# A change to a kernel

A Trainium2 kernel in raw Bass. Each change is traced through the code before it is run; then its result is given, and at the end why.

## The inputs

From the reference program:

~~~python
D_MODEL = 1024
BATCH = 1
SEQ = 256
DEPTH = 1
CHUNK = 64
D_MIX = D_MODEL
N_GROUPS = 4
GROUP_W = D_MIX // N_GROUPS
HEAD_DIM = 64
FOX_HEADS = GROUP_W // HEAD_DIM
FOX_DH = HEAD_DIM
Q_BLOCK = 128
FOX_BIAS_INIT = 2.0
GDN_HEADS = GROUP_W // HEAD_DIM
GDN_DK = HEAD_DIM
GDN_DV = HEAD_DIM
GDN_CONV = 4
HG_HEADS = GROUP_W // HEAD_DIM
HG_DK = HEAD_DIM
HG_DV = HEAD_DIM
HG_KW = HG_HEADS * HG_DK
GLA_HEADS = GROUP_W // HEAD_DIM
GLA_DV = HEAD_DIM
GLA_DK = HEAD_DIM // 2
GLA_KW = GLA_HEADS * GLA_DK
GLA_RANK = 16
GLA_NORM = 16.0
LA_BLOCK = 16
D_FF = ((8 * D_MODEL // 3 + 255) // 256) * 256
FFN_CONV = 3
EPS = 1e-6
IN_SIZES = (
    3 * GROUP_W, FOX_HEADS,
    3 * GROUP_W, GDN_HEADS, GDN_HEADS, GROUP_W,
    HG_KW, HG_KW, GROUP_W, GROUP_W,
    2 * GLA_KW, GROUP_W, GLA_RANK, GROUP_W,
)
IN_COLS = sum(IN_SIZES)
DEPTH_2 = 2
N_A_LAYERS = DEPTH_2 // 2
N_B_LAYERS = DEPTH_2 - N_A_LAYERS
CONV_WIDTH = 3
N_HEADS = 8
HEAD_DIM_2 = D_MODEL // (2 * N_HEADS)
def setup_inputs(seed=0):
    out = dict(first_inputs(seed))
    for name, value in second_inputs(seed + 1).items():
        if name != "x":
            out[name + "_2"] = value
    return out
def setup_inputs(seed=0):
    import zlib
    import numpy as np
    out = dict(_drawn_inputs(seed))
    spreads = {}
    factors = {'fox_b_f': 67.952, 'gla_b_gk': 3.324, 'ffn_conv_b': 2.87, 'g_pre_ple_2': 4.64}
    for name, (base, spread) in spreads.items():
        noise = np.random.default_rng([zlib.crc32(name.encode()), seed]).standard_normal(out[name].shape)
        drawn = base * np.exp(spread * noise) if base else spread * noise
        out[name] = jnp.asarray(drawn.astype(out[name].dtype))
    for name, factor in factors.items():
        out[name] = (out[name] * factor).astype(out[name].dtype)
    return out
~~~

## The kernel

This version passes the check below. Parts that the changes do not touch are left out, as marked.

~~~python
import math
from contextlib import ExitStack
import numpy as np
import concourse.bass as bass
from concourse import mybir
F = mybir.dt.float32
R = mybir.dt.float32r
I32 = mybir.dt.int32
ALU = mybir.AluOpType
ACT = mybir.ActivationFunctionType
AX = mybir.AxisListType.X
P = 128
TOK = 256
# ... lines 14 to 44 left out
MASKS = ("e1", "e2", "e4", "e8", "e16", "e32", "e64", "after", "tri", "ones", "tri_again",
# ... lines 46 to 64 left out
T_PARTS = 5
# ... lines 66 to 91 left out
def build(nc, weights, small_in, x_in, masks_in, ident_in, channel_in, row_in, w_gk_in, p_in, table_in,
          onehot_in, flip_in, last_gain_in, out):
    bias_dram = nc.dram_tensor("bias_by_distance", (N_HEADS, N_DIST), F, kind="Internal").ap()
    with ExitStack() as ctx:
        sems = {}
        def sem(name):
            if name not in sems:
                sems[name] = ctx.enter_context(nc.semaphore(name))
            return sems[name]
# ... lines 101 to 118 left out
        ones = sb("ones", [P, P])
# ... lines 120 to 125 left out
        arena_store = sb("arena", [P, ARENA])
        arena = {"at": 0, "n": 0}
# ... lines 128 to 201 left out
        sq4 = xn.rearrange("p t n -> p (t n)").rearrange("p (b n) -> p b n", b=4)
# ... lines 203 to 227 left out
        sum_y = place([P, 512])
# ... lines 229 to 302 left out
        def y_square(q, i):
            return sum(SQUARES_OF_POST[:q]) + i
        def y_sum(q, i=1):
            return sum(SUMS_OF_POST[:q]) + i
# ... lines 307 to 313 left out
        def _(sp):
# ... lines 315 to 322 left out
            for half, done in enumerate((sem("half_loaded"), raw_loaded[2])):
                part = slice(half * BLK // 2, (half + 1) * BLK // 2)
                sp.dma_start(raw[:, 2, part], weights[1][:, part]).then_inc(done, 16)
# ... lines 326 to 350 left out
        def _(pool):
            own, count = sem("pool_own"), [0]
            def link(ins):
                count[0] += 1
                ins.then_inc(own, 1)
                pool.wait_ge(own, count[0])
            pool.memset(eps[:, :], EPS).then_inc(once("eps_set")[0], 1)
            pool.memset(ones[:, :], 1.0).then_inc(once("ones_set")[0], 1)
# ... lines 359 to 361 left out
            link(pool.memset(table, NEG))
# ... lines 363 to 375 left out
        def _(pe):
# ... lines 377 to 415 left out
                last.then_inc(block_used, 1)
            def add(o, lhs, rhs, start=False, stop=False):
                return pe.matmul(o, lhs, rhs, start=start, stop=stop, skip_group_check=True)
            def columns_by_chunk(p, n0, banks, operand):
                a_hi, a_lo = operand
                for k in range(KC):
                    for lo in range(2):
                        pe.wait_ge(lo_chunk if lo else hi_chunk, chunk_at(p, k))
                        for j, bank in enumerate(banks):
                            slot = (n0 + j) % RING
                            if k == 0 and lo == 0:
                                block_ready(n0 + j)
                            for f in range(2):
                                at = k * 256 + f * P
                                o = PS[:, bank, f * TOK:(f + 1) * TOK]
                                if lo:
                                    last = add(o, w_hi[:, slot, at:at + P], a_lo[:, k, :], False, k == KC - 1)
                                    if k == KC - 1 and f == 1:
                                        last.then_inc(block_used, 1)
                                else:
                                    add(o, w_hi[:, slot, at:at + P], a_hi[:, k, :], k == 0 and f == 0)
                                    add(o, w_lo[:, slot, at:at + P], a_hi[:, k, :])
            def columns_by_part(n0, bank, low_last, middle, chunks=None):
                slot = n0 % RING
                def part(w, lo, first=False, last=False):
                    for f in range(2):
                        o = PS[:, bank, f * TOK:(f + 1) * TOK]
                        for k in range(KC):
                            if chunks is not None and f == 0:
                                pe.wait_ge(lo_chunk if lo else hi_chunk, chunks + k)
                            at = k * 256 + f * P
                            ins = add(o, w[:, slot, at:at + P], h_lo[:, k, :] if lo else h_hi[:, k, :],
                                      first and f == 0 and k == 0, last and k == KC - 1)
                    return ins
                pe.wait_ge(hi_ready, n0 + 1)
                part(w_hi, False, first=True)
                if low_last:
                    pe.wait_ge(lo_ready, n0 + 1)
                    part(w_lo, False)
                    middle()
                    part(w_hi, True, last=True).then_inc(block_used, 1)
                else:
                    part(w_hi, True)
                    middle()
                    pe.wait_ge(lo_ready, n0 + 1)
                    part(w_lo, False, last=True).then_inc(block_used, 1)
            def channel_rows(n0, slot, operand, k0, first, final, bank_of=lambda c: c // 2, signal=True, at_chunk=None,
                             order=range(KC), signals=(1, 3, 5)):
                block_ready(n0)
                a_hi, a_lo = operand
                for c in order:
                    if at_chunk:
                        at_chunk(c)
                    o = PS[:, bank_of(c), (c % 2) * TOK:(c % 2 + 1) * TOK]
                    for kk in range(2):
                        at = kk * D + c * P
                        ws_hi, ws_lo = w_hi[:, slot, at:at + P], w_lo[:, slot, at:at + P]
                        add(o, ws_hi, a_hi[:, k0 + kk, :], first and kk == 0 and c % 2 == 0)
                        add(o, ws_hi, a_lo[:, k0 + kk, :])
                        last = add(o, ws_lo, a_hi[:, k0 + kk, :], False, final and kk == 1)
                    if final and signal and c in signals:
                        last.then_inc(bank_summed, 1)
                last.then_inc(block_used, 1)
            def last_rows(n, operand, q):
                def other_half(c):
                    if c in (5, 7):
                        pe.wait_ge(sem("y_squares"), y_square(q, 4 if c == 5 else 3))
                channel_rows(n, n % RING, operand, 6, False, True, at_chunk=other_half, order=LAST_ORDER,
                             signals=(1, 3, 6, 4, 5))
            def keep_busy(n, bank):
                for _ in range(n):
                    add(PS[:, bank, :], zeros_r[:, 0:P], zeros_r[:, :], True, True)
            def mean_of_x(p, bank, total, by_token=False):
                if p == 0:
                    pe.wait_ge(*once("zeros"))
                pe.wait_ge(sem("x_sum"), p + 1)
                last = add(PS[:, bank, 0:TOK], ones[:, :], total[:, 0:TOK], True, True)
                if by_token:
                    for t in range(TT):
                        last = add(PS[:, bank, TOK + 2 * t:TOK + 2 * t + 2], total[:, t * P:(t + 1) * P], ones[:, 0:2], False, True)
# ... lines 496 to 504 stand in the diff
                    return
                add(o, ones[:, :], sum_y[:, TOK:512])
                pe.wait_ge(sem("y_squares"), y_square(q, 4))
                add(o, ones[:, :], sq4[:, 3, 0:TOK])
                pe.wait_ge(sem("y_squares"), y_square(q, 5))
                add(o, ones[:, :], sq4[:, 3, TOK:512], False, True).then_inc(sem("y_ms"), 1)
            def mean_of_products(q):
                pe.wait_ge(sem("x_rstd"), 5)
                o = PS[:, 7, 0:TOK]
                chunk = lambda c: sq4[:, c // 2, (c % 2) * TOK:(c % 2 + 1) * TOK]
                for c in range(KC):
                    pe.wait_ge(sem("y_squares"), y_square(q, c // 2 + 1 if c < 6 else c - 2))
                    last = add(o, ones[:, :], chunk(c), c == 0, c == KC - 1)
                last.then_inc(sem("y_ms"), 1)
            def last_layer(p, q):
                def token_major(slot, operand, k0, b, bank, first, final, high=True, low=True):
                    t, half = divmod(b, 2)
                    tok = slice(t * P, (t + 1) * P)
                    o = PS[:, bank, :]
                    for kk in range(2):
                        at = slice(kk * D + half * 512, kk * D + (half + 1) * 512)
                        hi, lo = (a[:, k0 + kk, tok] for a in operand)
                        if high:
                            add(o, hi, w_hi[:, slot, at], first and kk == 0)
                            last = add(o, lo, w_hi[:, slot, at])
                        if low:
                            last = add(o, hi, w_lo[:, slot, at], False, final and kk == 1)
                    return last
                n = STEP["ple_proj1"]
                block_ready(n)
                for b in range(4):
                    if b == 3:
                        pe.wait_ge(sem("y_rstd"), q + 1)
                    last = token_major(n % RING, (p_hi, p_lo), 0, b, 4 + b, True, True)
                last.then_inc(block_used, 1)
                n = STEP["ple_gate1"]
                gate = lambda j, b: token_major((n + j) % RING, operand_of(p + 1), 2 * j, b, b, j == 0, j == 3)
                for j in range(2):
                    pe.wait_ge(hi_chunk, chunk_at(p + 1, 2 * j + 1))
                    pe.wait_ge(lo_chunk, chunk_at(p + 1, 2 * j + 1))
                    block_ready(n + j)
                    for b in range(4):
                        if j == 0:
                            pe.wait_ge(sem("y_scaled"), T_PARTS * q + 2 + b)
                        last = gate(j, b)
                    last.then_inc(block_used, 1)
                def mean_by_token():
                    pe.wait_ge(sem("x_sum"), p + 2)
                    pe.wait_ge(sem("proj_copied"), 2)
                    for t in range(TT):
                        last = add(PS[:, 4, 2 * t:2 * t + 2], sum_x[:, t * P:(t + 1) * P], ones[:, 0:2], t == 0, True)
                    last.then_inc(sem("x_ms"), 1)
                def turn_x(b):
                    t, half = divmod(b, 2)
                    for c in range(4):
                        last = pe.transpose(PS[:, 4 + b, c * P:(c + 1) * P], x[:, 4 * half + c, t * P:(t + 1) * P], ident[:, :])
                    last.then_inc(sem("mixed_turned"), 1)
                for k in (2 * 2 + 1, KC - 1):
                    pe.wait_ge(hi_chunk, chunk_at(p + 1, k))
                    pe.wait_ge(lo_chunk, chunk_at(p + 1, k))
                pe.wait_ge(hi_ready, n + 3)
                for b in range(2):
                    token_major((n + 2) % RING, operand_of(p + 1), 4, b, b, False, False, low=False)
                pe.wait_ge(lo_ready, n + 3)
                for b in range(2):
                    token_major((n + 2) % RING, operand_of(p + 1), 4, b, b, False, False, high=False)
                mean_by_token()
                block_ready(n + 3)
                gate(3, 0).then_inc(bank_summed, 1)
                gate(3, 1).then_inc(bank_summed, 1)
                pe.wait_ge(sem("x_rstd"), p + 2)
                pe.wait_ge(sem("proj_copied"), 5)
                for b in range(4):
                    turn_x(b)
                gate(2, 2)
                gate(3, 2).then_inc(bank_summed, 1)
                gate(2, 3)
                gate(3, 3).then_inc(bank_summed, 1)
            def turn_mixed(banks):
                for t in range(TT):
                    for j in [2 * b + j for b in banks for j in range(2)]:
                        at = (j % 2) * TOK + t * P
                        last = pe.transpose(PS[:, 4 + j // 2, at:at + P], xn[:, t, j * P:(j + 1) * P], ident[:, :])
                        if t == TT - 1 and j % 2:
# ... lines 589 to 1108 left out
            def heads_mean(j):
# ... lines 1110 to 1112 left out
                mm(PS[:, mean_bank[j], :], ones[:, :], sq4[:, j, :]).then_inc(sem("head_ms"), 1)
# ... lines 1114 to 1154 left out
        def _(act):
# ... lines 1156 to 1159 left out
            def link(ins):
                mark(ins)
                act.wait_ge(own, count[0])
# ... lines 1163 to 1170 left out
            def prepare(p):
                hi = operand_of(p)[0]
                for b in range(4):
# ... lines 1174 to 1179 left out
                    act.activation(sq4[:, b, :], flat(x[:, 2 * b:2 * b + 2, :]), ACT.Square).then_inc(sem("x_squares"), 1)
            def first_chunks():
                for b in range(4):
# ... lines 1183 to 1193 left out
                    act.activation(sq4[:, b, :], flat(x[:, 2 * b:2 * b + 2, :]), ACT.Square).then_inc(sem("x_squares"), 1)
# ... lines 1195 to 1213 left out
            def squares_of_y(u, q, n_used):
                def square(b, half=slice(0, 512)):
                    act.activation(sq4[:, b, half], PS[:, b, half], ACT.Square).then_inc(sem("y_squares"), 1)
# ... lines 1217 to 1233 left out
            def rstd_y(q):
                act.wait_ge(sem("y_ms"), q + 1)
                link(act.activation(r_y, PS[:, 7, 0:TOK], ACT.Ln, scale=1.0 / D, bias=eps[:, :]))
# ... lines 1237 to 1263 left out
            def gates():
# ... lines 1265 to 1271 left out
                link(act.activation(gate_l, gate_z, ACT.Abs))
                link(act.activation(gate_l, gate_l, ACT.Exp, scale=-1.0))
# ... lines 1274 to 1288 left out
            def log_sigmoid(dst, k):
                s = sq[:, (k - 1) * 512:(k - 1) * 512 + dst.shape[1] * dst.shape[2]].rearrange("p (t n) -> p t n", t=TT)
                link(act.activation(s, dst, ACT.Abs))
                link(act.activation(s, s, ACT.Exp, scale=-1.0))
# ... lines 1293 to 1309 left out
            def rstd16(ready, done, scale, n=16):
                act.wait_ge(*once(ready))
                s = stat[:, 8:8 + n]
                link(act.activation(s, s, ACT.Ln, scale=scale, bias=eps[:, :]))
                act.activation(s, s, ACT.Exp, scale=-0.5).then_inc(once(done)[0], 1)
# ... lines 1315 to 1352 left out
            def heads_rstd(k):
                act.wait_ge(sem("group_sums"), k + 1)
                s = stat[:, 8:24]
                link(act.activation(s, s, ACT.Ln, scale=1.0 / DH, bias=eps[:, :]))
# ... lines 1357 to 1597 left out
            def ffn_and_ple(layer, p, q):
# ... lines 1599 to 1621 left out
                done = sem("gate_sigmoid")
                z = (s_gate, hidden, y_gate, y_up)
                for part in range(5):
                    act.wait_ge(sem("ple_z"), 5 * layer + part + 1)
                    v = flat(z[part]) if part < 3 else z[3][:, part - 3, :]
                    act.activation(v, v, ACT.Sigmoid).then_inc(done, 1)
# ... lines 1628 to 1634 left out
            def last_products(q):
# ... lines 1636 to 1640 left out
                def square(b):
                    act.wait_ge(sem("ple_product"), 5 + b + 1)
                    act.activation(sq4[:, b, :], by_quarter[:, b, :], ACT.Square, accum_out=sum_of_squares[:, b:b + 1]) \
                        .then_inc(sem("y_squares"), 1)
                def rstd(t):
                    act.wait_ge(sem("y_squares"), y_square(q, 2 * t + 2))
                    act.wait_ge(sem("y_sum"), y_sum(q, t + 1))
                    r = norm_r[:, t:t + 1]
                    link(act.activation(r, sum_of_squares[:, 2 * t + 1:2 * t + 2], ACT.Ln, scale=1.0 / D, bias=norm_bias[:, t:t + 1]))
# ... lines 1650 to 1662 left out
            def product_squares(layer, q, part):
                act.wait_ge(sem("ple_product"), 5 * layer + part + 1)
                at, n = (512 * part, 512) if part < 3 else (1536 + 256 * (part - 3), 256)
                act.activation(sq4.rearrange("p b n -> p (b n)")[:, at:at + n], flat(prod)[:, at:at + n], ACT.Square) \
                    .then_inc(sem("y_squares"), 1)
# ... lines 1668 to 1694 left out
            def head_squares(j):
                act.wait_ge(sem("heads_out"), j + 1)
                act.activation(sq4[:, j, :], PS[:, (2, 2, 5, 4)[j], :], ACT.Square).then_inc(sem("head_squares"), 1)
            def head_rstd(j):
                act.wait_ge(sem("head_ms"), j + 1)
                s = sq4[:, j, :]
                link(act.activation(s, PS[:, (3, 3, 6, 7)[j], :], ACT.Ln, scale=1.0 / P, bias=eps[:, :]))
# ... lines 1702 to 1766 left out
        def _(dve):
            own, count = sem("dve_own"), [0]
# ... lines 1769 to 1773 left out
            def link(ins):
                mark(ins)
                settle()
# ... lines 1777 to 1792 left out
            def sum_of_x(p, dst):
                dve.wait_ge(sem("x_squares"), 4 * p + 2)
                link(tt(dst, sq4[:, 0, :], sq4[:, 1, :], ALU.add))
                dve.wait_ge(sem("x_squares"), 4 * p + 3)
                link(tt(dst, dst, sq4[:, 2, :], ALU.add))
                dve.wait_ge(sem("x_squares"), 4 * p + 4)
                mark(tt(dst, dst, sq4[:, 3, :], ALU.add))
# ... lines 1800 to 1832 left out
            def sigmoid_rest(v):
                link(ts(v, v, 1.0, None, ALU.add))
# ... lines 1835 to 1864 left out
            def gk_logs():
# ... lines 1866 to 1868 left out
                link(stt(la[:, :, 2, :], la[:, :, 2, :], 0.0, s, ALU.min, ALU.subtract))
# ... lines 1870 to 1902 left out
            def gdn_norms():
                dve.wait_ge(*once("gdn_rstd"))
                link(ts(stat[:, 8:16], stat[:, 8:16], DH ** -0.5, None, ALU.mult))
# ... lines 1906 to 1932 left out
            def gdn_first_inverse():
                dve.wait_ge(sem("m_ready"), 1)
                dve.wait_ge(*once("decay_turned"))
                link(tt(inv, m_gd, units(packed(6), 8), ALU.mult))
                tt(inv, units(packed(-1), 8), inv, ALU.subtract).then_inc(sem("inv_ready"), 1)
            def gdn_first_turned():
# ... lines 1939 to 1942 left out
                link(tt(inv_t, mt_gd, units(packed(0), 8), ALU.mult))
# ... lines 1944 to 1983 left out
            def fox_and_gdn_norm():
# ... lines 1985 to 1987 left out
                link(tt(v, v, s, ALU.mult))
# ... lines 1989 to 2030 left out
            def fox_scale():
                dve.wait_ge(*once("fox_rstd"))
                st = stat[:, 8:24].rearrange("p (t s h) -> p t s h", t=TT, s=2)
                link(ts(st[:, :, 0, :], st[:, :, 0, :], DH ** -0.5, None, ALU.mult))
# ... lines 2035 to 2043 left out
            def fox_out(r):
                dve.wait_ge(sem("fox_probs"), 4 * (r + 1))
                sums = stat[:, 32:40].rearrange("p (t h) -> p t h", t=TT)[:, :, 2 * r:2 * r + 2]
                link(dve.reciprocal(sums, sums))
# ... lines 2048 to 2054 left out
            def la_keys():
# ... lines 2056 to 2059 left out
                link(stt(z, z, 0.0, s, ALU.max, ALU.add))
# ... lines 2061 to 2206 left out
                    dve.wait_ge(bank_summed, bank_sum(u, c // 2 + 1))
                else:
                    dve.wait_ge(block_used, n_used)
            def add_residual(u, n_used):
                def update(c):
                    chunk_done(u, c, n_used)
                    tt(x[:, c, :], x[:, c, :], PS[:, c // 2, (c % 2) * TOK:(c % 2 + 1) * TOK], ALU.add).then_inc(x_chunk, 1)
                update(0)
                update(1)
                chunk_lo(u + 1, 0)
                update(2)
                update(3)
                chunk_lo(u + 1, 1)
                ahead(n_used - 1)
                chunk_lo(u + 1, 2)
                update(4)
                update(5)
                chunk_lo(u + 1, 3)
                update(6)
                update(7)
                for c in range(4, KC):
                    chunk_lo(u + 1, c)
                sum_of_x(u + 1, sum_x)
            def add_post(u, q, y, banks_first=False, between=None):
                scaled, done = sem("y_scaled"), [T_PARTS * q]
                dve.wait_ge(sem("y_rstd"), q + 1)
                def scale(b, half=None):
                    if half is None:
                        tt(y_scaled[b], y(b), units(r_y, 2), ALU.mult).then_inc(scaled, 1)
                    else:
                        tt(y_scaled[b][:, half, :], y(b)[:, half, :], r_y, ALU.mult).then_inc(scaled, 1)
                def update(c):
                    dve.wait_ge(scaled, T_PARTS * q + (c + 1 if c < 2 else c // 2 + 2))
                    stt(x[:, c, :], y_scaled[c // 2][:, c % 2, :], ch("post", KC * q + c), x[:, c, :], ALU.mult, ALU.add) \
                        .then_inc(x_chunk, 1)
                lo = (lambda c: chunk_lo(u + 1, c)) if u < 7 else (lambda c: None)
                scale(0, 0)
                if u + 1 in (3, 5, 6):
                    dve.wait_ge(scaled, T_PARTS * q + 1)
                    hi = operand_of(u + 1)[0]
                    stt(hi[:, 0, :], y_scaled[0][:, 0, :], first_gain, first_x, ALU.mult, ALU.add).then_inc(hi_chunk, 1)
                update(0)
                scale(0, 1)
                if not banks_first:
                    dve.wait_ge(x_chunk, KC * u + 1)
                    lo(0)
                update(1)
                scale(1)
                if banks_first:
                    scale(2)
                    lo(0)
                lo(1) if banks_first else update(2)
                scale(3) if banks_first else lo(1)
                if banks_first:
                    update(2)
                update(3)
                if between is not None:
                    ahead(between)
                if not banks_first:
                    scale(2)
                lo(2)
                if banks_first:
                    lo(3)
                update(4)
                if not banks_first:
                    lo(3)
                update(5)
                if not banks_first:
                    scale(3)
                lo(4)
                update(6)
                lo(5)
                update(7)
                lo(6)
                lo(7)
                if u < 7:
                    sum_of_x(u + 1, sum_x)
            def sum_of_y(q):
                done = sem("y_sum")
                if q in (0, 3):
# ... lines 2287 to 2299 stand in the diff
                dve.wait_ge(sem("y_squares"), y_square(q, 3))
                tt(sum_y, sum_y, sq4[:, 2, :], ALU.add).then_inc(done, 1)
            add_residual(0, STEP["mix_out"] + 4)
            def older_taps(y, src, col, ready):
                for c in range(2):
                    stt(y[:, c, 1:TOK], src[:, c, 0:TOK - 1], channel[:, bass.ds(col(1) + c, 1)], y[:, c, 1:TOK],
                        ALU.mult, ALU.add).then_inc(ready[0], 1)
                dve.wait_ge(ready[0], ready[1])
                for c in range(2):
                    ins = stt(y[:, c, 2:TOK], src[:, c, 0:TOK - 2], channel[:, bass.ds(col(0) + c, 1)], y[:, c, 2:TOK],
                              ALU.mult, ALU.add)
                return ins
            def ffn(f, p):
                n0 = STEP[f"ffn{f}"]
                conv = PC[f"ffn_conv{f}"]
                def split_of(n_base, step, i):
                    split(n_base + step * i, n_base % RING)
                def read(z, bank, done, q, n_used):
                    dve.wait_ge(block_used, n_used)
                    tt(z, pair(bank), units(r_x[:, 0:TOK], 2), ALU.mult).then_inc(done, 1)
                    dve.wait_ge(done, q + (PAIRS * f + 1))
                def read_wide(z, bank, done, q, n_used, copied):
                    dve.wait_ge(block_used, n_used)
                    dve.wait_ge(sem("low_copied"), copied)
                    tt(z, PS[:, bank:bank + 2, 0:TOK], low, ALU.add).then_inc(sem("parts_added"), 1)
                    dve.wait_ge(sem("parts_added"), copied)
                    tt(z, z, units(r_x[:, 0:TOK], 2), ALU.mult).then_inc(done, 1)
                    dve.wait_ge(done, q + (PAIRS * f + 1))
                def gate(q):
                    dve.wait_ge(sem("gate_last_tap"), q + (PAIRS * f + 1))
                    older_taps(y_gate, z_gate, lambda tap: 2 * q + (conv + tap * 2 * FT),
                               (sem("first_taps"), 4 * q + (4 * PAIRS * f + 2))).then_inc(sem("gate_convolved"), 1)
                def up(q):
                    dve.wait_ge(sem("up_last_tap"), q + (PAIRS * f + 1))
                    older_taps(y_up, z_up, lambda tap: 2 * q + (conv + tap * 2 * FT + FT),
                               (sem("first_taps"), 4 * q + (4 * PAIRS * f + 4))).then_inc(sem("up_convolved"), 1)
                    dve.wait_ge(sem("up_convolved"), q + (PAIRS * f + 1))
                    dve.wait_ge(sem("gate_silu"), q + (PAIRS * f + 1))
                    tt(hidden, s_gate, y_up, ALU.mult).then_inc(sem("hidden_ready"), 1)
                def hid_part(q, odd):
                    dve.wait_ge(sem("hidden_hi"), q + (PAIRS * f + 1))
                    tt(hid[odd][1], hidden, hid[odd][0].bitcast(F), ALU.subtract).then_inc(sem("hidden_split"), 1)
                def triple(q, n_base, step, i, odd):
                    read_wide(z_gate, 4, sem("gate_read"), q, n_base + 1 + step * i, 2 * q + (low_base(f) - 4))
                    split_of(n_base + 3, step, i)
                    gate(q)
                    read_wide(z_up, 6, sem("up_read"), q, n_base + 2 + step * i, 2 * q + (low_base(f) - 3))
                    split_of(n_base + 4, step, i)
                    up(q)
                    split_of(n_base + 5, step, i)
                    hid_part(q, odd)
                ahead(n0)
                fold_sum(sum_x)
                ahead(n0 + 1)
                dve.wait_ge(sem("x_rstd"), p + 1)
                read(z_gate, 4, sem("gate_read"), 0, n0 + 1)
                ahead(n0 + 2)
                gate(0)
                read(z_up, 5, sem("up_read"), 0, n0 + 2)
                ahead(n0 + 3)
                up(0)
                read(z_gate, 6, sem("gate_read"), 1, n0 + 3)
                ahead(n0 + 4)
                hid_part(0, 0)
                gate(1)
                read(z_up, 7, sem("up_read"), 1, n0 + 4)
                ahead(n0 + 5)
                up(1)
                read_wide(z_gate, 4, sem("gate_read"), 2, n0 + 5, low_base(f) + 1)
                hid_part(1, 1)
                if f:
                    dve.wait_ge(sem("p_hi"), f)
                    tt(p_lo, p_tok, p_hi.bitcast(F), ALU.subtract).then_inc(sem("p_split"), 1)
                gate(2)
                ahead(n0 + 6)
                read(z_up, 6, sem("up_read"), 2, n0 + 6)
                up(2)
                ahead(n0 + 7)
                hid_part(2, 0)
                with dve.Fori(1, 5) as i:
# ... lines 2380 to 2389 left out
            for i in range(4):
# ... lines 2391 to 2419 left out
                if i == 0:
                    link(tt(z_gate, pair(SC_BANKS[0][2]), units(r_x[:, 0:TOK], 2), ALU.mult))
                else:
                    add_parts(z_gate, SC_BANKS[i][2], n + 3, WIDE + 3 * i)
                    link(tt(z_gate, z_gate, units(r_x[:, 0:TOK], 2), ALU.mult))
# ... lines 2425 to 2477 left out
            def last_products(z, q):
# ... lines 2479 to 2485 left out
                def bias(t):
                    dve.wait_ge(sem("y_squares"), y_square(q, 2 * t + 1))
                    ts(norm_bias[:, t:t + 1], sum_of_squares[:, 2 * t:2 * t + 1], 1.0 / D, EPS, ALU.mult, ALU.add) \
                        .then_inc(sem("y_sum"), 1)
# ... lines 2490 to 2517 left out
            def lambda_sums():
                lv4 = rows("lambda", 256).rearrange("p (a b d) -> p a b d", a=2, b=2)
                lj = lg1[0].rearrange("p a n -> p (a n)")[:, 0:P].rearrange("p (a d) -> p a d", a=2)
                link(tt(lj, lv4[:, :, 0, :], lv4[:, :, 1, :], ALU.mult))
                dve.tensor_reduce(lam[:, 0:2], lj, AX, ALU.add).then_inc(sem("lambda_sums"), 1)
            def lambda_minus():
                dve.wait_ge(*once("lambda_exps"))
                link(tt(lam[:, 2:3], lam[:, 1:2], lam[:, 0:1], ALU.subtract))
                link(ts(lam[:, 3:4], lam[:, 2:3], -LAMBDA_INIT, None, ALU.add))
# ... lines 2527 to 2549 left out
            def combine(h):
# ... lines 2551 to 2554 left out
                link(dve.reciprocal(a[:, 8:12], a[:, 4:8]))
# ... lines 2556 to 2563 left out
            def head_norm(j):
                dve.wait_ge(sem("head_rstd"), j + 1)
                stt(q_t[:, 2 * j:2 * j + 2, :], pair((2, 2, 5, 4)[j]), 1.0 - LAMBDA_INIT,
                    sq4[:, j, :].rearrange("p (c n) -> p c n", c=2), ALU.mult, ALU.mult).then_inc(sem("heads_normed"), 1)
# ... lines 2568 to 2675 left out
def mask_table():
# ... lines 2677 to 2679 left out
    one = {"tri": r <= c, "ones": r >= 0 * c, "after": r > c, "blk_tri": same & (r <= c), "blk_after": same & (r > c),
# ... lines 2681 to 2728 left out
~~~

## The check

Each version is built for the chip and then run in the instruction-level simulator with its race detector on. The run must end, and the outputs must be finite and agree with the reference within bounds. A version can fail by a data race, a semaphore race, a deadlock, NaN or inf, wrong values, a read of memory that it has not written, or a refusal by the build. The simulator fills memory that was never written with NaN and refuses most reads of bytes that still belong to an earlier tile. The race detector takes semaphore waits and drains, with what follows from them, as order. Queue order serves between TensorE's matmuls and transposes, except in the row-tile case below; on another engine it does not order a compute instruction's write after an earlier compute instruction's read, whatever the distance. It also counts as data races, when nothing orders them, two engines on one PSUM bank and 32-partition quadrant, reads included; two matmuls from different row tiles of one tiling mode into one bank and quadrant; and two Pool instructions in which different Q7 cores both read or both write the same 16 partitions, the cores being counted from each operand's start partition. A wait on an engine's compute instruction covers its earlier compute instructions. Most reads of SBUF or PSUM bytes last written under another tensor's name are refused, padding included.

## Change 1, to the kernel above

~~~diff
--- before.py
+++ after.py
@@ -496,9 +496,11 @@
                 last.then_inc(sem("x_ms"), 1)
             def mean_of_y(q):
                 o = PS[:, 7, 0:TOK]
-                pe.wait_ge(sem("y_sum"), y_sum(q))
-                add(o, ones[:, :], sum_y[:, 0:TOK], True)
                 if q in (0, 3):
+                    pe.wait_ge(sem("y_squares"), y_square(q, 5))
+                    add(o, ones[:, :], sq4[:, 2, TOK:512], True)
+                    pe.wait_ge(sem("y_sum"), y_sum(q))
+                    add(o, ones[:, :], sum_y[:, 0:TOK])
                     pe.wait_ge(sem("y_squares"), y_square(q, 6))
                     add(o, ones[:, :], sq4[:, 3, TOK:512], False, True).then_inc(sem("y_ms"), 1)
                     keep_busy(8, 4)
@@ -2287,13 +2289,10 @@
                     total = sum_y[:, 0:TOK]
                     dve.wait_ge(sem("y_squares"), y_square(q, 2))
                     link(tt(sum_y, sq4[:, 0, :], sq4[:, 1, :], ALU.add))
-                    link(tt(total, total, sum_y[:, TOK:512], ALU.add))
-                    dve.wait_ge(sem("y_squares"), y_square(q, 3))
-                    link(tt(total, total, sq4[:, 3, 0:TOK], ALU.add))
                     dve.wait_ge(sem("y_squares"), y_square(q, 4))
-                    link(tt(total, total, sq4[:, 2, 0:TOK], ALU.add))
-                    dve.wait_ge(sem("y_squares"), y_square(q, 5))
-                    tt(total, total, sq4[:, 2, TOK:512], ALU.add).then_inc(done, 1)
+                    both = sum_y.rearrange("p (a n) -> p a n", a=2)
+                    link(tt(both, both, sq4[:, 2:4, 0:TOK], ALU.add))
+                    tt(total, total, sum_y[:, TOK:512], ALU.add).then_inc(done, 1)
                     return
                 dve.wait_ge(sem("y_squares"), y_square(q, 2))
                 link(tt(sum_y, sq4[:, 0, :], sq4[:, 1, :], ALU.add))
~~~

### Trace

**Step 1. The hunks.**
- Hunk 1, `mean_of_y(q)` on TensorE: the wait on `y_sum(q)` and the opening matmul over `sum_y[:, 0:TOK]` move from before `if q in (0, 3):` to inside it. A new wait on `y_square(q, 5)` and a new opening matmul over `sq4[:, 2, TOK:512]` go in front of them. Output is bank 7, columns 0:256.
- Hunk 2, `sum_of_y(q)` on VectorE, branch `q in (0, 3)`: four `[P, 256]` adds and waits for squares 3, 4 and 5 become one add on a `[P, 2, 256]` view and one fold, after a wait for square 4. The single `done` increment stays.

**Step 2. Arithmetic for q = 0 and q = 3, VectorE side.**
The first `link(tt(sum_y, sq4[:, 0, :], sq4[:, 1, :], ALU.add))` gives c0+c2 in columns 0:256 and c1+c3 in 256:512. The view `both` has a=0 on columns 0:256 and a=1 on 256:512. `sq4[:, 2:4, 0:TOK]` supplies c4 and c6. After it the halves hold c0+c2+c4 and c1+c3+c6. The fold into `total` gives c0+c1+c2+c3+c4+c6. Chunks 5 and 7 are missing, so TensorE must supply them.

**Step 3. Arithmetic for q = 0 and q = 3, TensorE side.**
`add(o, ones[:, :], sq4[:, 2, TOK:512], True)` adds c5, then `sum_y[:, 0:TOK]` adds six chunks, then `sq4[:, 3, TOK:512]` adds c7. All eight are present once. The first has `start`, the last has `stop`. The sum is right.

**Step 4. Are the squares those that the waits count?**
The body of `squares_of_y` is partly left out. The old waits fix enough: square 3 preceded the read of `sq4[:, 3, 0:TOK]`, square 4 that of `sq4[:, 2, 0:TOK]`, square 5 that of `sq4[:, 2, TOK:512]`, and square 6 that of `sq4[:, 3, TOK:512]`. The new VectorE add waits for 4, which covers c6 and c4. The new matmul waits for 5, which covers c5. Both waits suffice.

**Step 5. Same-engine order and operands on VectorE.**
The Trainium skill's Vector page says that the pipeline flush does not make a same-engine read after write safe. The first add and the add over `both` are both wrapped in `link`, which marks and settles before the fold. The operands are SBUF views with matching `[P, 2, 256]` shapes, and in-place use is element for element. This closes.

**Step 6. Does the earlier opening matmul meet an old reader of bank 7?**
For q = 0 and 3 it used to follow a VectorE semaphore and now follows ScalarE's fifth square. The last VectorE use of bank 7 in the FFN is `read_wide(z_up, 6, ...)`, over banks 6 and 7. Its result goes through `up` to `hidden_ready`, from there to the hidden operand, the final rows of y, and then their squares. The intermediate ScalarE lines are left out, but the final rows cannot be formed without that hidden block. No conflict shows in the printed lines.

**Step 7. What remains for a q outside (0, 3)?**
The old text ran two lines for every q:
`pe.wait_ge(sem("y_sum"), y_sum(q))` and `add(o, ones[:, :], sum_y[:, 0:TOK], True)`.
The new text has both only under `if q in (0, 3):`. That branch ends in `return`. After it, another q reaches directly
`add(o, ones[:, :], sum_y[:, TOK:512])`.
No `else` restores the two lines; the hunk ends at `keep_busy(8, 4)` and the unchanged `return` follows.

**Step 8. Is that path reached?**
The call sites are left out. The tail of `mean_of_y` reads `sum_y[:, TOK:512]`, then waits for squares 4 and 5. VectorE keeps the matching unbranched tail of `sum_of_y`, which fills all 512 columns and ends with `tt(sum_y, sum_y, sq4[:, 2, :], ALU.add).then_inc(done, 1)`. The five posts include the two FFNs, it seems, and the PLE posts have `mean_of_products` and `last_products`. The remaining one, the second layer's mixer at q = 2, is what this tail fits. Both tails would be dead code otherwise, so q = 2 is taken to use them.

**Step 9. Order of the `sum_y` read at q = 2.**
VectorE waits for square 2, writes `sum_y` from banks 0 and 1, waits for square 3, and rewrites all of `sum_y` before signalling `y_sum`. TensorE now issues the matmul reading columns 256:512 with no wait in front of it inside the function. Could an earlier wait cover it? `last_rows` waits on `y_square(q, 4)` and `y_square(q, 3)`, which are ScalarE increments. Square 3 releases the VectorE rewrite but does not show that it has finished. The waits for squares 4 and 5 stand after the read, and are also ScalarE's. The matmul's read and VectorE's second write of `sum_y` are therefore unordered: a data race.

**Step 10. Values on the same path.**
The `sum_y[:, 0:TOK]` half, c0+c2+c4, is never added. The first matmul also lacks `start`. The Trainium skill's PSUM page says that such a matmul adds where the written bit is set and overwrites where it is clear, so old bank 7 contents may be added. The mean square would be wrong even with the timing right. The `y_ms` increment still comes from the last matmul, so nothing stalls here.

**Step 11. The semaphore side.**
`y_sum` still gets one increment per q in `(0, 3)`, so its counts do not shift. At q = 2 the increment now has no TensorE waiter in this function, which does not block anything.

**Step 12. Weighing.**
The q = 0 and q = 3 rewrite holds in sum and in order. The fault is the lost wait and lost opening matmul at q = 2. The unordered read of `sum_y` against VectorE's write is met before any output comparison, and it does not depend on a lucky schedule, since no semaphore joins the two. Wrong values rank second. The forecast is a data race on `sum_y`. What remains uncertain is the left-out call site for q = 2.

Verdict before the run: it fails with a data race (chance of passing: 5 in 100).

### Result

The version failed with a data race.

~~~text
RaceCondition: Single-core race (core 0)
WRITE(arena) without proper synchronization with prior op READ(arena) which is PE instruction #4977, but this WRITE is only synchronized with PE instructions through #4952.
Prior Instruction I-4200 :  PE Matmult out=[dt.float32@PS_set+3584:[[4096, 128], [1, 256]]] in=[dt.float32@arena_set+8196:[[24344, 128], [1, 256]], dt.float32@ones_set:[[128, 128], [1, 128]]] start_tensor_calc=False stop_tensor_calc=False tile_size=(128, 128) tile_position=(0, 0) 
Current Instruction I-9281 : DVE TensorTensor wait:S[y_squares]>=8 out=[dt.float32@arena_set+7940:[[24344, 128], [1, 512]]] in=[dt.float32@xn_set:[[2048, 128], [1, 512]], dt.float32@xn_set+512:[[2048, 128], [1, 512]]] op=AluOpType.add  update:S[dve_own]++1
~~~

## Trying a fix

Step 9 found this. `sum_y` starts at `arena_set+7940`; PE's I-4200 reads `+8196`, 256 columns on. DVE's I-9281, waiting for `y_squares` 8, is `sum_of_y`'s first write, likely at q = 1 (6 + 2), not q = 2. The tail needs its lost wait and opening matmul.

~~~diff
--- before.py
+++ after.py
@@ -506,4 +506,6 @@
                     keep_busy(8, 4)
                     return
+                pe.wait_ge(sem("y_sum"), y_sum(q))
+                add(o, ones[:, :], sum_y[:, 0:TOK], True)
                 add(o, ones[:, :], sum_y[:, TOK:512])
                 pe.wait_ge(sem("y_squares"), y_square(q, 4))
~~~

The tail again waits for VectorE's finished `sum_y`, opens bank 7 with `start` and adds both halves, as in the passing version. No count changes, and q = 0 and q = 3 keep their new order. The remaining risk is their earlier opening matmul on bank 7, now ahead of the `y_sum` wait: left-out readers of that bank could race. The hidden-block dependency makes that unlikely. Chance of passing: 90 in 100.

The patched version passed the check.

The pass confirms that the restored wait and opening matmul cure the fault; the patched version was not run on a chip. Nothing of the change is given up: the tail gets back its old lines, and q = 0 and q = 3 keep their new ones. q = 1 rests on a left-out table. The forecast's "hidden-block dependency" was a guess from left-out lines; the pass shows no race on bank 7 but does not prove that reason.

## Why change 1 failed

The rule comes from the check: between two engines, only semaphore waits and drains, with what follows from them, are order. The overview skill page also calls unsynchronised access to one memory by two engines a real hazard.

Before the change, the `y_sum` wait stood ahead of the branch and protected every q. A chip would be harmed: the read can take stale sums, and even with lucky timing half of `sum_y` is never added.

The trace in hindsight. The forecast was right. Steps 7 and 9 decided it: the lost wait before the `sum_y[:, TOK:512]` read.

Step 8 is false in "q = 2 is what this tail fits". The message's wait for 8 points to q = 1, if q = 0 has six squares, as its wait for square 6 suggests. With q = 1 contributing any squares, q = 2 would wait for more. That step was a guess from left-out call sites. Its "The five posts include the two FFNs" has no printed line behind it either, and its count is wrong: the kernel has six posts. Steps 9 to 12 carry the same q = 2 on.

Step 6 takes q = 0 and q = 3 for FFN posts, which no printed line shows. `last_rows` waits for square 4 before chunk 5 and for square 3 before chunk 7, the order of squares that step 4 finds for q = 0 and 3. It takes operand chunks 6 and 7, while each `hid` operand is split from a two-chunk `hidden`. Step 6's argument about bank 7 is therefore unsupported, although the patched version passed with that matmul in place.

Step 9 pairs the read with VectorE's "second write"; the reported write is the first add. The pair in step 9 is unordered too, but was not reported.

Step 10's second fault, the missing term and missing `start`, is absent from the patched version; its values alone were not run. That pass also supports steps 2 to 5 on the regrouped sum.

To carry over. When a shared wait and an opening matmul move into one branch, trace the other branch as well: check that each of its reads is still ordered after the producer's write, by a wait of its own or by one that implies it, and that it keeps every term and the `start` flag.
